# A change to a kernel

A Trainium2 kernel in raw Bass. Each change is traced through the code before it is run; then its result is given, and at the end why.

## The inputs

From the reference program:

~~~python
D_MODEL = 1024
BATCH = 1
SEQ = 256
DEPTH = 2
GRID_W = 64
CTX_LEN = 256
BRANCH_WIDTH = D_MODEL // 2
N_BRANCH = 3
HEAD_DIM = 64
NA_HEADS = BRANCH_WIDTH // HEAD_DIM
NA_KH_MAX = 8
NA_KW = 16
ROPE_THETA = 10000.0
NEG_INF = -1e30
POOL_WINDOWS = (2, 4, 8, 16)
POOL_GROUPS = len(POOL_WINDOWS)
POOL_GROUP_DIM = BRANCH_WIDTH // POOL_GROUPS
HY_ORDER = 2
HY_SHORT = 3
HY_EMB_DIM = 33
HY_FILTER_HIDDEN = 64
HY_MIN_DECAY = math.log(1e-2) / 0.3
HY_MAX_DECAY = math.log(1e-2) / 1.5
N_EXPERTS = 16
N_GROUPS = 4
EXPERTS_PER_GROUP = N_EXPERTS // N_GROUPS
TOP_K = 2
EXPERT_FF = D_MODEL // 2
N_MOD = 6
RMS_EPS = 1e-6
POOL_OFF = 3 * BRANCH_WIDTH
HY_OFF = POOL_OFF + BRANCH_WIDTH
GATE_OFF = HY_OFF + (HY_ORDER + 1) * BRANCH_WIDTH
IN_WIDTH = GATE_OFF + N_BRANCH * D_MODEL
kernel_name = 'hybrid_natten_pool_hyena_moe_dit'
~~~

The reference program's inputs, by name, type and shape:

~~~text
x: float32 [1, 256, 1024]
c: float32 [1, 1024]
ctx: float32 [1, 256, 1024]
c_ctx: float32 [1024]
norm1_g: float32 [2, 1024]
norm2_g: float32 [2, 1024]
w_mod: float32 [2, 1024, 6144]
b_mod: float32 [2, 6144]
w_in: float32 [2, 1024, 6656]
rpb: float32 [2, 8, 15, 31]
pool_w: float32 [2, 4, 128, 128]
pool_scale: float32 [2, 512]
hy_short_w: float32 [2, 3, 1536]
hy_short_b: float32 [2, 1536]
hy_w1: float32 [2, 33, 64]
hy_b1: float32 [2, 64]
hy_freq: float32 [2, 64]
hy_w2: float32 [2, 64, 64]
hy_b2: float32 [2, 64]
hy_w3: float32 [2, 64, 2048]
hy_skip: float32 [2, 2, 512]
w_branch: float32 [2, 3, 512, 1024]
w_out: float32 [2, 1024, 1024]
w_router: float32 [1024, 16]
router_bias: float32 [16]
w_gate_e: float32 [2, 16, 1024, 512]
w_up_e: float32 [2, 16, 1024, 512]
w_down_e: float32 [2, 16, 512, 1024]
final_g: float32 [1024]
~~~

## The kernel

This version passes the check below. Parts that the changes do not touch are left out, as marked.

~~~python
from contextlib import ExitStack
import concourse.bass as bass
from concourse import mybir
P = 128
D = 1024
DK = D // P
SEQ = 256
CTX = 256
NT = SEQ + CTX
DEPTH = 2
BW = D // 2
BK = BW // P
HEADS = 8
DH = 64
GRID = 64
KW = 16
E_N = 16
FF = 512
FK = FF // P
N_MOD = 6
MOD_T = N_MOD * DK
NTAP = 3
HY_H = 64
HY_E = 33
HY_O = 2
EPS = 1e-6
RPB_W = 2 * KW - 1
# ... lines 28 to 30 left out
ALU = mybir.AluOpType
ACT = mybir.ActivationFunctionType
AX = mybir.AxisListType
RS = 3
RW = 2048
WS = 4
AHEAD = 2
MOD_C = 24
MOD_G = MOD_C // 2
MOD_FIRST = 4
MOD_EARLY, MOD_MID, MOD_LATE = 5, 8, 10
IN_C = 14
MERGE_C = 18
OUT_C = 4
EXP_C = 6 * E_N
CAP = [128, 64]
XS = 6
XH = 3
X_DVE = 1536
HALVES = 2 * (IN_C + 2 * MERGE_C // 3 + OUT_C)
C_G1, C_G2, C_BMOD = 0, 8, 16
C_PS = C_BMOD + MOD_T
C_TAP = C_PS + BK
C_SB = C_TAP + NTAP * 12
C_SKIP = C_SB + 12
C_FILT = C_SKIP + HY_O * BK
C_N = C_FILT + 3
IN_ORDER = [8, 9, 10, 11, 12, 13, 6, 7, 0, 1, 2, 3, 4, 5]
# ... lines 59 to 61 left out
POOL_PAD = 8
POOL_L = SEQ + 2 * POOL_PAD
TWO_PI = 6.283185307179586
def build(nc, a, out):
    ctx = ExitStack()
    with ctx:
        def sb(name, shape, dt=F32):
            return ctx.enter_context(nc.sbuf_tensor(name, shape, dt))
        def sem(name):
            return ctx.enter_context(nc.semaphore(name))
        def sems(name, n=DEPTH):
            return [sem(f"{name}{i}") for i in range(n)]
        def both(name):
            return [sem(name)] * DEPTH
        def tcols(l):
            return NT if l == 0 else SEQ
        def streams(l):
            return 2 if l == 0 else 1
        h_rows = [nc.dram_tensor(f"h_rows{l}", [NT, D], F32).ap() for l in range(DEPTH)]
        y_rows = [nc.dram_tensor(f"y_rows{l}", [E_N * tcols(l), D], F32).ap() for l in range(DEPTH)]
        slot_tok = [nc.dram_tensor(f"slot_tok{l}", [E_N * NT, 1], F32).ap() for l in range(DEPTH)]
# ... lines 83 to 93 left out
        earlier = sb("earlier", [P, 16])
# ... lines 95 to 102 left out
        cc = sb("cc", [P, 3, DK * 2])
        poolw = sb("poolw", [P, BK, P])
        rbias = sb("rbias", [P, E_N])
        mods = sb("mods", [P, MOD_T, 2])
# ... lines 107 to 109 left out
        MIX = 22528
        mix = sb("mix", [P, MIX])
        def area(o, n):
            assert o + n <= MIX
            return mix[:, o:o + n]
        ys = area(0, 6144).rearrange("p (n c t) -> p n c t", n=3, c=BK)
        qT = ys[:, 0]
        ys_pool = ys[:, 1]
        hv = ys[:, 2]
        kT = area(6144, 2048).rearrange("p (c t) -> p c t", c=BK)
# ... lines 120 to 142 left out
        ps_b = work[:, 1152:1152 + 2 * POOL_L].rearrange("p (s t) -> p s t", s=2)
        ypool = work[:, 2048:4096].rearrange("p (c t) -> p c t", c=BK)
        zt = work[:, 0:1024].rearrange("p (j c) -> p j c", j=2)
        hy_y = work[:, 1024:3072].rearrange("p (f c) -> p f c", f=4)
# ... lines 147 to 187 left out
        bank = [ctx.enter_context(nc.psum_tensor(f"bank{i}", [P, 512], F32)) for i in range(8)]
# ... lines 189 to 193 left out
        w_l = sem("weight_half_split")
        w_u = sem("weight_half_used")
# ... lines 196 to 205 left out
        m_co = both("mod_columns_ready")
        m_tk = both("mod_columns_taken")
        m_d = both("mod_ready")
        n_sq = sem("norm_squares")
# ... lines 210 to 215 left out
        j_c = sems("conv_centre")
        j_d = sems("proj_taken_dve")
        j_a = sems("proj_taken_act")
        pw_pe = both("pool_products")
# ... lines 220 to 296 left out
        def mbank(l, g):
            return bank[(4 if l and g < MOD_EARLY else 5) + g % 2]
# ... lines 299 to 301 left out
        def win(l, c):
            return a["w_in"][l].rearrange("(k p) n -> p k n", p=P)[:, :, c * 256:(c + 1) * 256]
# ... lines 304 to 316 left out
        def rview(slot, k):
            return ring[:, slot, :].rearrange("p (k n) -> p k n", k=k)
        def merge_chunk(m):
            n, r = divmod(m, DK)
            return 6 * n + 3 * (r // 4) + 2 * (r % 4 // 2)
        def mod_after(l):
            return MOD_AFTER_0 if l == 0 else MOD_AFTER_1
# ... lines 324 to 343 left out
        def half_at(l, q):
            return at_of[("in", l, q // 2)] if q < 2 * IN_C else at_of[("merge", l, 0)]
        def fill(l, where):
            k = 2 // streams(l)
            return (k, 2 * k, k)[where]
        halves_to = [2 * sum(split_c[:i + 1]) for i in range(len(order))]
        direct_to = [i + 1 - sum(split_c[:i + 1]) for i in range(len(order))]
        def gate_up_chunk(l, s, i):
            n = (4, 8)[l]
            return i if s == 0 else n + (s - 1) * (n + n // 2) + i
        def down_chunk(l, s, i):
            n = (4, 8)[l]
            return gate_up_chunk(l, min(s + 1, EXP_C // (n + n // 2) - 1), n) + i if s + 1 < EXP_C // (n + n // 2) \
                else EXP_C - n // 2 + i
        def expert_chunk(l):
            pieces = {}
            for e in range(E_N):
                s, x, n = (e, 0, 1) if l == 0 else (e // 2, e % 2, 2)
                for h in range(2):
                    pieces[gate_up_chunk(l, s, n * h + x)] = ("w_gate_e", e, h)
                    pieces[gate_up_chunk(l, s, n * (2 + h) + x)] = ("w_up_e", e, h)
                    pieces[down_chunk(l, s, n * h + x)] = ("w_down_e", e, h)
            return [pieces[c] for c in range(EXP_C)]
        def full_at(idx):
            return 16 * (idx // RS + 1)
# ... lines 369 to 371 left out
        def _(sp):
# ... lines 373 to 375 left out
            def slot_free(at):
                at -= RS
                if at < 0:
                    return
                for l in range(DEPTH):
                    if at < before_experts[l] <= at + RS:
                        c = EXP_C - RS + (at + RS) % RS
                        sp.wait_ge(x_wd, EXP_C * l + c + 1)
                        sp.wait_ge(x_wp, EXP_C * l + c + 1)
                        return
                ring_free(at)
            def ring_free(at):
                if split_c[at]:
                    sp.wait_ge(w_l, halves_to[at])
                else:
                    sp.wait_ge(ring_used, direct_to[at])
# ... lines 392 to 408 left out
            def tables(l):
                if l == 0:
                    for dst, name in ((dft_f[:], "dft_f"), (dft_z[:], "dft_z"), (dft_i[:], "dft_i"), (edge[:], "edge"), (earlier[:], "earlier"),
                                      (nyq[:], "nyq"), (slot0[:], "slot0"), (tok_id[:], "tok_id"),
                                      (par[1][:], "par1"), (fin_g[:], "fin_g"), (rbias[:], "router_bias")):
                        sp.dma_start(dst, a[name]).then_inc(s_ldl[l], 16)
                else:
                    sp.wait_ge(z_x[l - 1], 16 * l)
                for dst, src in ((w3s, a["hy_w3"][l]), (decay, a["decay"]), (fz, a["filter_in"]),
                                 (fw1, a["hy_w1"][l]), (fw2, a["hy_w2"][l]),
                                 (poolw[:], a["pool_w"][l].rearrange("g c d -> c g d"))):
                    sp.dma_start(dst, src).then_inc(s_ldl[l], 16)
            for l in range(DEPTH):
# ... lines 422 to 444 left out
                with sp.If(most > CAP[l]):
                    X = CAP[0] // CAP[l]
# ... lines 447 to 467 left out
        def _(pool):
            for l in range(DEPTH):
                T = tcols(l)
                nt = T // P
                def trail(q, slot, x, raw):
                    pool.wait_ge(w_h, q + 1)
                    pool.tensor_tensor(w_lo[:, slot], rview(raw, 8)[:, :, x * P:(x + 1) * P],
                                       w_hi[:, slot].bitcast(F32), ALU.subtract).then_inc(w_l, 1)
# ... lines 476 to 510 left out
                def split(c):
                    pool.wait_ge(x_wh, c + 1)
                    if c >= XH:
                        pool.wait_ge(x_u, c - XH + 1)
                    pool.tensor_tensor(xlo[c % XH][:, X_DVE:2048], xraw[0][c % XS][:, X_DVE:2048],
                                       xhi[c % XH][:, X_DVE:2048].bitcast(F32), ALU.subtract).then_inc(x_wp, 1)
                def splits(cs):
                    if l == 0:
                        for c in cs:
                            split(c)
# ... lines 521 to 523 left out
                def gather(e, dst, done):
                    pool.indirect_dma_start(
                        out=dst, out_offset=None, in_=h_rows[l][0:tcols(l), :],
                        in_offset=bass.IndirectOffsetOnAxis(ap=e, axis=0)).then_inc(done, 16)
                def store(s):
                    pool.wait_ge(x_ya[l], 16 * l + s + 1)
                    pool.wait_ge(x_yd[l], 16 * l + s + 1)
                    pool.dma_start(y_rows[l][s * P:(s + 1) * P, :], yb[:, s % 2, :]).then_inc(x_st[l][s % 2], 16)
                NS = E_N * CAP[l] // P
# ... lines 533 to 552 left out
                def combine(rows):
                    for j in range(nt):
                        for i in range(2):
                            pool.indirect_dma_start(
                                out=(fa if i == 0 else fb)[:, j, :], out_offset=None, in_=y_rows[l][0:rows, :],
                                in_offset=bass.IndirectOffsetOnAxis(ap=didx[:, i, j:j + 1], axis=0)
                            ).then_inc(z_g[j], 16)
# ... lines 560 to 574 left out
        def _(pe):
            mm = nc.tensor.matmul
            tp = nc.tensor.transpose
            def norm_pe(inst, cols):
                for k in range(DK):
                    pe.wait_ge(n_sq, inst * DK + k + 1)
                    mm(bank[7][:, 0:cols], ones, sqb[:, k % 2, 0:cols], start=k == 0, stop=k == DK - 1
                       ).then_inc(n_mm, 1)
            def mm3(dst, stat, mov, start, stop):
                first = mm(dst, stat[0], mov[0], start=start, stop=False)
                mm(dst, stat[1], mov[0], start=False, stop=False)
                return first, mm(dst, stat[0], mov[1], start=False, stop=stop)
            def mod_columns(l, g):
                pe.wait_ge(m_ev[l], 12 * l + g + 1)
                for c in range(4):
                    last = mm(mbank(l, g)[:, 2 * c:2 * c + 2], mrow[:, g % 2, c * P:(c + 1) * P], sel2[:],
                              start=True, stop=True)
                last.then_inc(m_co[l], 1)
            def mod(l, g):
                if g >= 2:
                    pe.wait_ge(m_tk[l], 12 * l + g - 1)
                for h in range(2):
                    at = at_of[("mod", l, 2 * g + h)]
                    pe.wait_ge(ring_full[at % RS], full_at(at))
                    for k in range(4):
                        last = mm(mbank(l, g)[32 * k:32 * k + 32, :], csil[:, 4 * h + k, :],
                                  rview(at % RS, 4)[:, k, :], start=h == 0, stop=h == 1)
                    last.then_inc(ring_used, 1)
                ends = [e - 1 for e in ((MOD_FIRST, MOD_G) if l == 0 else (MOD_EARLY, MOD_MID, MOD_LATE, MOD_G))]
                if g and g - 1 not in ends:
                    mod_columns(l, g - 1)
                if g in ends:
                    mod_columns(l, g)
# ... lines 608 to 612 left out
            for l in range(DEPTH):
                T = tcols(l)
                S = streams(l)
                q0 = l * HALVES
                def w_part(slot, k):
                    return w_hi[:, slot, k, :], w_lo[:, slot, k, :]
                def h_part(k, c0, c1):
                    return h_hi[:, k, c0:c1], h_lo[:, k, c0:c1]
                def filters(o):
                    if o:
                        pe.wait_ge(f_d[l], 8 * l + 5)
                    for i in range(2):
                        for j in range(2):
                            last = mm(fbank[2 * i + j][:], fhid[0:HY_H, 2, j * P:(j + 1) * P],
                                      w3s[:, (2 * o + i) * BW:(2 * o + i + 1) * BW], start=True, stop=True)
                    last.then_inc(f_p[l], 1)
                def spectra_a(o):
                    pe.wait_ge(f_d[l], 8 * l + 3 + 3 * o)
                    for j in range(2):
                        mm(bank[7][:], ones, fabs_[:, j, :], start=j == 0, stop=j == 1)
                    for f in range(2):
                        for j in range(2):
                            mm(bank[2 + f][:], dft_f[:, j, f * P:(f + 1) * P], fpm[:, 0, j, :],
                               start=j == 0, stop=j == 1)
                    for j in range(2):
                        last = mm(bank[4][0:1, :], nyq[:, j:j + 1], fpm[:, 0, j, :], start=j == 0, stop=j == 1)
                    last.then_inc(f_p[l], 1)
                def spectra_b(o):
                    pe.wait_ge(f_d[l], 8 * l + 4 + 3 * o)
                    for f in range(2):
                        for j in range(2):
                            last = mm(bank[2 + f][:], dft_f[:, j, (2 + f) * P:(3 + f) * P], fpm[:, 1, j, :],
                                      start=j == 0, stop=j == 1)
                    last.then_inc(f_p[l], 1)
                def filter_part(g):
                    if g == 0:
                        pe.wait_ge(s_ldl[l], 16 * (17 if l == 0 else 6))
                        mm(bank[2][0:HY_H, 0:SEQ], fw1, fz, start=True, stop=True).then_inc(f_p[l], 1)
                    elif g == 2:
                        pe.wait_ge(f_a[l], 2 * l + 1)
                        mm(bank[3][0:HY_H, 0:SEQ], fw2, fhid[0:HY_H, 1, :], start=True, stop=True
                           ).then_inc(f_p[l], 1)
                    elif g == 3:
                        pe.wait_ge(f_a[l], 2 * l + 2)
                        filters(0)
                    elif g == 7:
                        filters(1)
                    elif g in (5, 9):
                        spectra_a(g // 9)
                    elif g in (6, 10):
                        spectra_b(g // 10)
                if l:
                    norm_pe(2 * l, NT)
                    for g in range(MOD_MID, MOD_LATE):
                        mod(l, g)
                def proj_tile(g):
                    cols = NT if g >= 20 else T
                    b = bank[g % 2 if g < 12 else g % 4 if g < 16 else 6 + g % 2]
                    pe.wait_ge(w_l, q0 + g + 1)
                    for k in range(DK):
                        if g == 0:
                            pe.wait_ge(h_l, 2 * DK * l + k + 1)
                        first, last = mm3(b[:, 0:cols], w_part(g % WS, k), h_part(k, 0, cols), k == 0, k == DK - 1)
                        if g and k == 0:
                            first.then_inc(w_u, 1)
                    last.then_inc(j_pe[l], 1)
                def value_tile(i, j):
                    pe.wait_ge(w_l, q0 + 24 + 2 * i + 2)
                    for k in range(DK):
                        w = [v[:, 2 * i:2 * i + 2, k, :] for v in (w_hi, w_lo)]
                        first, last = mm3(bank[6 + j % 2][:, 0:256].rearrange("p (x n) -> p x n", x=2),
                                          h_part(k, j * P, (j + 1) * P), w, k == 0, k == DK - 1)
                        if j + k == 0:
                            first.then_inc(w_u, 2 if i else 1)
                    last.then_inc(j_pe[l], 1)
                done = [0]
                def fill_tiles(n):
                    for u in range(done[0], done[0] + n):
                        if u >= 2:
                            pe.wait_ge(j_a[l], u - 1)
                        if u < 8:
                            proj_tile(16 + u)
                        else:
                            value_tile((u - 8) // 4, u % 4)
                    done[0] += n
                for g in range(16):
                    if g in (14, 15):
                        pe.wait_ge(f_d[l], 8 * l + 8)
                    elif g >= 2:
                        pe.wait_ge(j_d[l], g - 1)
                    proj_tile(g)
                    filter_part(g)
                    if g in mod_after(l):
                        mod(l, mod_after(l)[g])
                pe.wait_ge(j_d[l], 16)
                for c in range(BK):
                    mm(bank[4 + c][:, 0:T], poolw[:, c, :], ypool[:, c, 0:T], start=True, stop=True
                       ).then_inc(pw_pe[l], 1)
                pe.wait_ge(pw_a[l], 4 * l + BK)
                n = 0
                for o in range(HY_O):
                    for s in range(S):
                        if n:
                            pe.wait_ge(y_z[l], BK * n)
                        pe.wait_ge(y_fo[l], 8 * l + 2 * n + 2)
                        for j in range(2):
                            for c in range(BK):
                                last = tp(bank[4 + j][:, c * P:(c + 1) * P], hy_f[:, j, c, :], ident)
                            last.then_inc(y_tp[l], 1)
                        fill_tiles(fill(l, 0))
                        pe.wait_ge(y_zt[l], 2 * n + 2)
                        for f in (0, 2, 1, 3):
                            mm(bank[f][:], dft_z[:, f * P:(f + 1) * P], zt[:, f // 2, :], start=True, stop=True
                               ).then_inc(y_f[l], 1)
                        fill_tiles(fill(l, 1))
                        pe.wait_ge(y_m[l], 2 * n + 2)
                        for c in range(BK):
                            for i in range(2):
                                for f in range(2):
                                    last = mm(bank[4 + c // 2][:, c % 2 * SEQ + i * P:c % 2 * SEQ + (i + 1) * P],
                                              hy_y[:, 2 * i + f, c * P:(c + 1) * P], dft_i[:, 2 * i + f, :],
                                              start=f == 0, stop=f == 1)
                            last.then_inc(y_i[l], 1)
                        fill_tiles(fill(l, 2))
                        n += 1
                pe.wait_ge(j_pe[l], 32)
                pe.nop().then_inc(w_u, 2)
                for i, src in enumerate((qT, kT)):
                    for c in range(BK):
                        u = i * BK + c
                        if u >= 2:
                            pe.wait_ge(r_d[l], 8 * l + u - 1)
                        elif u == 0:
                            pe.wait_ge(y_z[l], 2 * S * BK)
                            pe.wait_ge(j_a[l], 16)
                        mm(bank[6 + u % 2][:, 0:SEQ], perm, src[:, c, 0:SEQ], start=True, stop=True
                           ).then_inc(r_pe[l], 1)
                pe.wait_ge(r_d[l], 8 * l + 8)
                units = units_of[l]
                U = len(units)
                def scores(h):
                    c, p0 = h // 2, (h % 2) * DH
                    rows = slice(p0, p0 + DH)
                    for i, (x, s) in enumerate(units):
                        u = h * U + i
                        if h >= deep[l]:
                            pe.wait_ge(a_ex[l], u - deep[l] * U + 1)
                        b = bank[h % deep[l] * U + i]
                        if s == 0:
                            mm(b[:, 0:SEQ], qrot[rows, c, x * P:(x + 1) * P], krot[rows, c, :], start=True, stop=True)
                            last = mm(b[:, SEQ:NT], qT[rows, c, x * P:(x + 1) * P], kT[rows, c, SEQ:NT],
                                      start=True, stop=True)
                        else:
                            last = mm(b[:, 0:SEQ], qT[rows, c, SEQ + x * P:SEQ + (x + 1) * P], kT[rows, c, SEQ:NT],
                                      start=True, stop=True)
                        last.then_inc(a_sc[l], 1)
                def transposes(h):
                    if h:
                        pe.wait_ge(a_ev[l], (U // 2 + 1) * h)
                    for i, (x, s) in enumerate(units):
                        pe.wait_ge(a_nm[l], h * U + i + 1)
                        for k in range(4 if s == 0 else 2):
                            b = bank[4 + (k // 2 if s == 0 else 2)]
                            col = (k % 2) * SEQ + x * P
                            last = tp(b[:, col:col + P], prob[:, h % deep[l] * U + i, k * P:(k + 1) * P], ident)
                        if x == 1:
                            last.then_inc(a_tr[l], 1)
# ... lines 780 to 808 left out
                        def gate(carry):
                            for k in range(DK):
                                first, last = mm3(bank[m % 2][:, 0:T], w_part(m % WS, k), h_part(k, 0, T),
                                                  k == 0, k == DK - 1)
                                if k == 0 and carry is not None:
                                    first.then_inc(carry, 1)
                            last.then_inc(g_pe[l], 1)
                        def branch(carry):
                            for k in range(BK):
                                last = mm(bank[2 + m % 2][:, 0:T], rview(bslot, 4)[:, k, r * P:(r + 1) * P],
                                          ys[:, bass.ds(n, 1), k, 0:T], start=k == 0, stop=k == BK - 1)
                                if k == 0 and carry is not None:
                                    last.then_inc(carry, 1)
                            last.then_inc(g_pe[l], 1)
# ... lines 823 to 847 left out
                def next_mod(g0, g1):
                    if l + 1 < DEPTH:
                        for g in range(g0, g1):
                            mod(l + 1, g)
# ... lines 852 to 882 left out
                if l + 1 < DEPTH:
                    pe.wait_ge(m_tk[l + 1], MOD_G * (l + 1) + MOD_EARLY)
                pe.wait_ge(t_ev[l], 8 * l + 2 * nt)
                NS = E_N * CAP[l] // P
                M = CAP[l]
                def rows_t(e):
                    pe.wait_ge(x_g[l][e % 2], 128 * l + 16 * (e // 2 + 1))
                    if e:
                        pe.wait_ge(x_ha[l], 16 * l + e)
                        pe.wait_ge(x_hd[l], 16 * l + e)
                    for i in range(2):
                        for k in range(4):
                            last = tp(bank[i][:, k * P:(k + 1) * P], hg[:, e % 2, (4 * i + k) * P:(4 * i + k + 1) * P],
                                      ident)
                    last.then_inc(x_tr[l], 1)
                def taken(c):
                    pe.wait_ge(x_wh, c + 1)
                    pe.wait_ge(x_wd, c + 1)
                    pe.wait_ge(x_wp, c + 1)
                def landed(c):
                    pe.wait_ge(x_full[c % XS], 16 * (EXP_C // XS * l + c // XS + 1))
# ... lines 904 to 929 left out
                def hidden_t(s):
                    pe.wait_ge(x_hid[l], 16 * l + s + 1)
                    for k in range(FK):
                        last = tp(bank[4][:, k * P:(k + 1) * P], hid[:, s % 2, k * P:(k + 1) * P], ident)
                    last.then_inc(x_ht[l], 1)
# ... lines 935 to 976 left out
                with pe.If(most > CAP[l]):
                    X = CAP[0] // CAP[l]
# ... lines 979 to 1018 left out
                if l + 1 < DEPTH:
                    pe.wait_ge(x_ya[l], 16 * l + NS)
                    pe.wait_ge(x_yd[l], 16 * l + NS)
                    for g in range(MOD_EARLY, MOD_MID):
                        mod(l + 1, g)
                    pe.wait_ge(m_tk[l + 1], MOD_G * (l + 1) + MOD_MID)
                pe.wait_ge(z_f[l], 4 * l + nt)
                pe.wait_ge(x_ya[l], 16 * l + NS)
# ... lines 1027 to 1040 left out
        def _(act):
            A = nc.scalar.activation
            def norm_act_root(inst, cols, nstream):
                if inst:
                    l = (inst - 1) // 2
                    act.wait_ge(o_d[l] if inst % 2 else z_x[l], 8 * nstream if inst % 2 else 16 * (l + 1))
                for k in range(DK):
                    if k >= 2:
                        act.wait_ge(n_mm, inst * DK + k - 1)
                    A(sqb[:, k % 2, 0:cols], xT[:, k, 0:cols], ACT.Square).then_inc(n_sq, 1)
                act.wait_ge(n_a, inst + 1)
                A(nrm[:, 1, 0:cols], nrm[:, 0, 0:cols], ACT.Sqrt).then_inc(n_s, 1)
            def norm_act_scale(inst, cols, nstream):
                for k in range(DK):
                    act.wait_ge(n_x, inst * DK + k + 1)
                    if inst == 4:
                        A(hT[:, k, 0:cols], hT[:, k, 0:cols], ACT.Identity, scale=fin_g[:, k:k + 1]).then_inc(n_h, 1)
                        continue
                    w = inst % 2
                    for s in range(nstream):
                        v = hT[:, k, s * SEQ:(s + 1) * SEQ]
                        last = A(v, v, ACT.Identity, scale=gs[:, w, k, s:s + 1],
                                 bias=mods[:, 3 * w * DK + k, s:s + 1])
                    last.then_inc(n_h, 1)
                    if w == 0:
                        act.wait_ge(n_h, inst * DK + k + 1)
                        A(h_hi[:, k, :], hT[:, k, :], ACT.Copy).then_inc(h_h, 1)
            def norm_act(inst, cols, nstream):
                norm_act_root(inst, cols, nstream)
                norm_act_scale(inst, cols, nstream)
            def mod_rows(l, g):
                act.wait_ge(ring_used, direct_to[at_of[("mod", l, 2 * g + 1)]])
                if g >= 2:
                    act.wait_ge(m_co[l], 12 * l + g - 1)
                A(mrow[:, g % 2, :], mbank(l, g)[:, :], ACT.Copy).then_inc(m_ev[l], 1)
            def mod_take(l, g):
                act.wait_ge(m_co[l], 12 * l + g + 1)
                dst = mods_next if g < MOD_MID else mods
                for m in range(4):
                    last = A(dst[:, 4 * g + m, :], mbank(l, g)[:, 2 * m:2 * m + 2], ACT.Identity,
                             bias=par[l][:, C_BMOD + 4 * g + m:C_BMOD + 4 * g + m + 1])
                last.then_inc(m_tk[l], 1)
            def mod_next(l, g0, g1):
                if l >= DEPTH:
                    return
                for g in range(g0, g1):
                    mod_rows(l, g)
                    if g not in (0, MOD_EARLY, MOD_MID, MOD_LATE):
                        mod_take(l, g - 1)
                    if g + 1 in (MOD_EARLY, MOD_MID, MOD_LATE, MOD_G):
                        mod_take(l, g)
            act.wait_ge(s_ld, 16 * 5)
            A(cc[:, 1, :], cc[:, 0, :], ACT.Exp, scale=-1.0).then_inc(s_ce, 1)
            norm_act_root(0, NT, 2)
            for g in range(MOD_FIRST):
                mod_rows(0, g)
            for l in range(DEPTH):
                T = tcols(l)
                S = streams(l)
                pc = par[l]
                q0 = l * HALVES
                def lead(q, slot, x, raw, full):
                    act.wait_ge(ring_full[raw], full)
                    if not isinstance(q, int) or q >= WS:
                        act.wait_ge(w_u, q - (WS - 1))
                    A(w_hi[:, slot], rview(raw, 8)[:, :, x * P:(x + 1) * P], ACT.Copy).then_inc(w_h, 1)
                def lead_in(q):
                    at = half_at(l, q)
                    lead(q0 + q, q % WS, q % 2, at % RS, full_at(at))
                for q in range(AHEAD):
                    lead_in(q)
                if l:
                    norm_act_root(2 * l, NT, 2)
                    mod_next(l, MOD_MID, MOD_LATE)
                act.wait_ge(m_d[l], 2 * l + 1)
                norm_act_scale(2 * l, NT, 2)
                for g in range(12):
                    lead_in(g + AHEAD)
                    act.wait_ge(j_pe[l], g + 1)
                    dst = hv[:, g, 0:T] if g < 4 else hx[:, (g - 4) // 4, g % 4, 0:T]
                    A(dst, bank[g % 2][:, 0:T], ACT.Identity, scale=pc[:, C_TAP + 12 + g:C_TAP + 13 + g],
                      bias=pc[:, C_SB + g:C_SB + g + 1]).then_inc(j_c[l], 1)
                    if g in (0, 2):
                        act.wait_ge(f_d[l], 8 * l + 1 + g // 2)
                        A(fhid[0:HY_H, 1 + g // 2, :], fhid[0:HY_H, 0, :], ACT.Sin).then_inc(f_a[l], 1)
                    if g in mod_after(l):
                        if l == 0:
                            mod_rows(l, mod_after(l)[g])
                        else:
                            mod_next(l, mod_after(l)[g], mod_after(l)[g] + 1)
                for g in range(12, 16):
                    lead_in(g + AHEAD)
                for c in range(BK):
                    act.wait_ge(pw_pe[l], 4 * l + c + 1)
                    A(ys_pool[:, c, 0:T], bank[4 + c][:, 0:T], ACT.Copy, scale=pc[:, C_PS + c:C_PS + c + 1]
                      ).then_inc(pw_a[l], 1)
                done = [16]
                def take_tiles(n):
                    for g in range(done[0], done[0] + n):
                        if g < 24:
                            lead_in(g + AHEAD)
                        elif g % 4 == 0:
                            for x in range(2):
                                lead_in(26 + (g - 24) // 2 + x)
                        act.wait_ge(j_pe[l], g + 1)
                        b = bank[6 + g % 2]
                        if g < 20:
                            A(qT[:, g - 16, 0:T], b[:, 0:T], ACT.Copy, scale=DH ** -0.5).then_inc(j_a[l], 1)
                        elif g < 24:
                            A(kT[:, g - 20, :], b[:, :], ACT.Copy).then_inc(j_a[l], 1)
                        else:
                            h, j = divmod(g - 24, 4)
                            A(vtok[:, j, h * 256:(h + 1) * 256], b[:, 0:256], ACT.Copy).then_inc(j_a[l], 1)
                    done[0] += n
                for n in range(2 * S):
                    if n:
                        act.wait_ge(y_f[l], 4 * n)
                    for j in range(2):
                        act.wait_ge(y_tp[l], 2 * n + j + 1)
                        A(zt[:, j, :], bank[4 + j][:, :], ACT.Copy).then_inc(y_zt[l], 1)
                    take_tiles(sum(fill(l, w) for w in range(3)))
                units = units_of[l]
                U = len(units)
                def exps(h):
                    for i, (x, s) in enumerate(units):
                        act.wait_ge(a_mx[l], h * U + i + 1)
                        if h >= deep[l]:
                            act.wait_ge(a_tr[l], (U // 2) * (h - deep[l]) + s + 1)
                        w = NT if s == 0 else SEQ
                        v = h % deep[l] * U + i
                        A(prob[:, v, 0:w], bank[v][:, 0:w], ACT.Exp, bias=pstat[:, v, 0:1],
                          accum_out=pstat[:, v, 1:2]).then_inc(a_ex[l], 1)
                def evac(h):
                    act.wait_ge(a_tr[l], (U // 2) * h + 1)
                    if h >= 2:
                        act.wait_ge(a_pv[l], h - 1)
                    A(pT_s[:, h % 2, 0:2, :], bank[4][:, :].rearrange("p (k t) -> p k t", k=2), ACT.Copy
                      ).then_inc(a_ev[l], 1)
                    A(pT_s[:, h % 2, 2:4, :], bank[5][:, :].rearrange("p (k t) -> p k t", k=2), ACT.Copy
                      ).then_inc(a_ev[l], 1)
                    if S == 2:
                        act.wait_ge(a_tr[l], 2 * h + 2)
                        A(pT_s[:, h % 2, 4:6, :], bank[6][:, :].rearrange("p (k t) -> p k t", k=2), ACT.Copy
                          ).then_inc(a_ev[l], 1)
                def attended(h):
                    act.wait_ge(a_pv[l], h + 1)
                    c, p0 = h // 2, (h % 2) * DH
                    A(qT[p0:p0 + DH, c, 0:T], bank[7][p0:p0 + DH, 0:T], ACT.Copy).then_inc(a_o[l], 1)
                act.wait_ge(y_z[l], 2 * S * BK)
                exps(0)
# ... lines 1191 to 1200 left out
                with act.Fori(0, 3) as n:
                    for m in range(DK):
# ... lines 1203 to 1206 left out
                        act.wait_ge(g_d[l], n * DK + (m + 1))
                        A(gate_t[:, m % 2, 0:T], bank[m % 2][:, 0:T], ACT.Tanh, scale=0.5).then_inc(g_t[l], 1)
                act.wait_ge(g_pe[l], 3 * 2 * DK)
                for k in range(DK):
                    act.wait_ge(g_d[l], 2 + 2 * DK + k + 1)
                    A(h_hi[:, k, 0:T], merged[:, k, 0:T], ACT.Copy).then_inc(h_h, 1)
                for m in range(AHEAD, DK):
                    at = at_of[("out", l, m // 2)]
# ... lines 1215 to 1220 left out
                act.wait_ge(q_lg[l], 2 * l + 1)
                A(logit[:, 0:T], bank[7][0:E_N, 0:T], ACT.Copy).then_inc(q_ex[l], 1)
                act.wait_ge(q_lg[l], 2 * l + 2)
                A(rt[:, 1, 0:nt * E_N], bank[6][:, 0:nt * E_N], ACT.Exp, scale=-1.0).then_inc(q_ex[l], 1)
                for j in range(nt):
                    for i in range(2):
                        act.wait_ge(t_pe[l], 8 * l + 2 * j + i + 1)
                        A(htok[:, j, :].rearrange("p (k b x) -> p b x k", k=DK, b=DK)[:, 4 * i:4 * i + 4],
                          bank[2 * (j % 2) + i][:, :].rearrange("p (b x k) -> p b x k", b=4, k=DK), ACT.Copy
                          ).then_inc(t_ev[l], 1)
                mod_next(l + 1, 1, MOD_EARLY)
                def split(c):
                    act.wait_ge(x_full[c % XS], 16 * (c // XS + 1))
                    if c >= XH:
                        act.wait_ge(x_u, c - XH + 1)
                    A(xhi[c % XH], xraw[0][c % XS], ACT.Copy).then_inc(x_wh, 1)
                def splits(cs):
                    if l == 0:
                        for c in cs:
                            split(c)
                def rows_in(e):
                    act.wait_ge(x_tr[l], 16 * l + e + 1)
                    if l:
                        A(heT[:, 0, 0:4, :], bank[0][:, :].rearrange("p (k t) -> p k t", k=4), ACT.Copy
                          ).then_inc(x_ha[l], 1)
                        return
                    A(heT_hi[:, 0:4, :], bank[0][:, :].rearrange("p (k t) -> p k t", k=4), ACT.Copy).then_inc(x_hh, 1)
                    A(heT_hi[:, 4:8, :], bank[1][:, :].rearrange("p (k t) -> p k t", k=4), ACT.Copy).then_inc(x_ha[l], 1)
                def tanh(s):
                    act.wait_ge(x_u, EXP_C * l + gate_up_chunk(l, s, 2 * l + 1) + 1)
                    A(thb[:, s % 2, :], bank[2][:, :], ACT.Tanh, scale=0.5).then_inc(x_th[l], 1)
                def hid_in(s):
                    act.wait_ge(x_ht[l], 16 * l + s + 1)
                    A(hidT[:, 0, :, :] if l else hidT_hi, bank[4][:, :].rearrange("p (k t) -> p k t", k=4), ACT.Copy
                      ).then_inc(x_hte[l], 1)
                def y_out(s):
                    act.wait_ge(x_y[l], 16 * l + s + 1)
                    if s >= 2:
                        act.wait_ge(x_st[l][s % 2], 128 * l + 16 * (s // 2))
                    A(yb[:, s % 2, 0:512], bank[5][:, :], ACT.Copy).then_inc(x_ya[l], 1)
                NS = E_N * CAP[l] // P
                splits(range(XH))
# ... lines 1263 to 1280 left out
                with act.If(most > CAP[l]):
                    with act.Fori(0, (T // CAP[l] - 1) * NS) as b:
                        act.wait_ge(v_pe[l], b * 4 + 2)
                        A(thb[:, 0, :], bank[2][:, :], ACT.Tanh, scale=0.5).then_inc(v_a[l], 1)
                with act.Else():
                    act.nop()
                mod_next(l + 1, MOD_EARLY, MOD_MID)
                for j in range(nt):
                    act.wait_ge(z_g[j], 32 * (l + 1))
                    A(fa[:, j, :], fa[:, j, :], ACT.Copy, scale=wsel[:, 0, j:j + 1]).then_inc(z_s[l], 1)
            norm_act(4, SEQ, 1)
            for j in range(2):
                for i in range(2):
                    act.wait_ge(e_t, 2 * j + i + 1)
                    A(htok[:, j, i * 512:(i + 1) * 512], bank[2 * j + i][:, :], ACT.Copy).then_inc(e_c, 1)
        @block.vector
        def _(dve):
            V = nc.vector
            chain = [0]
            def link(ins, n=1):
                chain[0] += n
                ins.then_inc(dve_c, 1)
                dve.wait_ge(dve_c, chain[0])
            def norm_dve(inst, cols):
                norm_dve_root(inst, cols)
                norm_dve_scale(inst, cols)
            def norm_dve_root(inst, cols):
                dve.wait_ge(n_mm, (inst + 1) * DK)
                V.tensor_scalar(nrm[:, 0, 0:cols], bank[7][:, 0:cols], 1.0 / D, EPS, ALU.mult, ALU.add).then_inc(n_a, 1)
                dve.wait_ge(n_s, inst + 1)
                link(V.reciprocal(nrm[:, 2, 0:cols], nrm[:, 1, 0:cols]))
                link(V.tensor_tensor(nrm[:, 3, 0:cols], nrm[:, 2, 0:cols], nrm[:, 2, 0:cols], ALU.mult))
                link(V.scalar_tensor_tensor(nrm[:, 3, 0:cols], nrm[:, 0, 0:cols], -0.5, nrm[:, 3, 0:cols],
                                            ALU.mult, ALU.mult))
                link(V.scalar_tensor_tensor(nrm[:, 1, 0:cols], nrm[:, 3, 0:cols], 1.5, nrm[:, 2, 0:cols],
                                            ALU.add, ALU.mult))
            def norm_dve_scale(inst, cols):
                lag = 2 if inst in (0, 2) else 0
                for k in range(DK + lag):
                    if k < DK:
                        V.tensor_tensor(hT[:, k, 0:cols], xT[:, k, 0:cols], nrm[:, 1, 0:cols], ALU.mult
                                        ).then_inc(n_x, 1)
                    if lag and k >= lag:
                        trail_h(k - lag, 8 * inst, hT, cols)
            def trail_h(k, before, src, cols):
                dve.wait_ge(h_h, before + k + 1)
                V.tensor_tensor(h_lo[:, k, 0:cols], src[:, k, 0:cols], h_hi[:, k, 0:cols].bitcast(F32), ALU.subtract
                                ).then_inc(h_l, 1)
            def mod_take(l, g):
                dve.wait_ge(m_co[l], 12 * l + g + 1)
                V.tensor_tensor(mods[:, 4 * g:4 * g + 4, :],
                                bank[5 + g % 2][:, 0:8].rearrange("p (m s) -> p m s", s=2),
                                par[l][:, C_BMOD + 4 * g:C_BMOD + 4 * g + 4].unsqueeze(2).to_broadcast([P, 4, 2]),
                                ALU.add).then_inc(m_tk[l], 1)
            def gains(l, w):
                for s in range(2):
                    last = V.scalar_tensor_tensor(gs[:, w, :, s], mods[:, (3 * w + 1) * DK:(3 * w + 2) * DK, s], 1.0,
                                                  par[l][:, C_G1 + 8 * w:C_G1 + 8 * w + 8], ALU.add, ALU.mult)
                return last
            def mod_first(l):
                for g in range(MOD_FIRST):
                    mod_take(l, g)
                dve.wait_ge(m_tk[l], 12 * l + MOD_FIRST)
                gains(l, 0).then_inc(m_d[l], 1)
            dve.wait_ge(s_ce, 1)
# ... lines 1346 to 1352 left out
            for l in range(DEPTH):
                T = tcols(l)
                S = streams(l)
                pc = par[l]
                fc = [pc[0:HY_H, C_FILT + i:C_FILT + i + 1] for i in range(3)]
                def angle(i):
                    dve.wait_ge(f_p[l], 8 * l + i + 1)
# ... lines 1360 to 1384 left out
                def normed_a(o):
                    dve.wait_ge(f_p[l], 8 * l + 4 + 3 * o)
                    link(V.reciprocal(fnorm, bank[7][:, :]))
                    V.tensor_tensor(spec[:, o, 0, :], bank[2][:, :], fnorm, ALU.mult)
                    V.tensor_tensor(spec[:, o, 1, :], bank[3][:, :], fnorm, ALU.mult).then_inc(f_d[l], 1)
                def normed_b(o):
                    dve.wait_ge(f_p[l], 8 * l + 5 + 3 * o)
                    V.tensor_tensor(spec[:, o, 2, :], bank[2][:, :], fnorm, ALU.mult)
                    link(V.tensor_tensor(spec[:, o, 3, :], bank[3][:, :], fnorm, ALU.mult))
                    V.tensor_tensor(spec[0:1, o, 2, :], bank[4][0:1, :], fnorm[0:1, :], ALU.mult).then_inc(f_d[l], 1)
                def filter_part(g):
                    if g in (0, 2):
                        angle(g // 2)
                    elif g in (3, 7):
                        taps(g // 7)
                    elif g in (5, 9):
                        normed_a(g // 9)
                    elif g in (6, 10):
                        normed_b(g // 10)
# ... lines 1404 to 1406 left out
                for g in range(12):
# ... lines 1408 to 1410 left out
                    src = bank[g % 2][:, 0:T].rearrange("p (s t) -> p s t", t=SEQ)
                    link(V.scalar_tensor_tensor(dst[:, :, 1:SEQ], src[:, :, 0:SEQ - 1], pc[:, C_TAP + g:C_TAP + g + 1],
                                                dst[:, :, 1:SEQ], ALU.mult, ALU.add))
                    V.scalar_tensor_tensor(dst[:, :, 0:SEQ - 1], src[:, :, 1:SEQ],
                                           pc[:, C_TAP + 24 + g:C_TAP + 25 + g], dst[:, :, 0:SEQ - 1],
                                           ALU.mult, ALU.add).then_inc(j_d[l], 1)
                    filter_part(g)
                    if l == 0 and mod_after(l).get(g, 0) > MOD_FIRST:
                        mod_take(l, mod_after(l)[g] - 1)
                if l == 0:
                    mod_take(l, MOD_G - 1)
                dve.wait_ge(m_tk[l], MOD_G * (l + 1))
                gains(l, 1)
                V.tensor_scalar(half_gate[:], mods[:, 2 * DK:3 * DK, :], 0.5, None, ALU.mult).then_inc(m_d[l], 1)
                link(V.memset(up[:, :, 0:POOL_PAD], 0.0))
                link(V.memset(up[:, :, POOL_PAD + SEQ:POOL_L], 0.0))
                for c in range(BK):
# ... lines 1428 to 1439 left out
                    for s in range(S):
                        for x, t in ((0, 0), (8, SEQ - 8)):
                            v = src[:, s, POOL_PAD + t:POOL_PAD + t + 8]
                            link(V.tensor_tensor(v, v, edge[:, c, x:x + 8], ALU.mult))
                    V.scalar_tensor_tensor(ypool[:, c, 0:T].rearrange("p (s t) -> p s t", t=SEQ),
                                           src[:, 0:S, POOL_PAD:POOL_PAD + SEQ], 1.0 / (2 << c),
                                           up[:, 0:S, POOL_PAD:POOL_PAD + SEQ], ALU.mult, ALU.subtract
                                           ).then_inc(j_d[l], 1)
                    dve.wait_ge(j_d[l], 12 + c + 1)
                dve.wait_ge(pw_a[l], 4 * l + BK)
                n = 0
                for o in range(HY_O):
                    for s in range(S):
# ... lines 1453 to 1474 left out
                        for h in range(2):
# ... lines 1476 to 1484 left out
                            for c in range(2):
                                sk = C_SKIP + o * BK + 2 * h + c
                                last = V.scalar_tensor_tensor(y[:, c, :], z[:, c, :], pc[:, sk:sk + 1], y[:, c, :],
                                                              ALU.mult, ALU.add)
                                last.then_inc(dve_c, 1) if c == 0 else link(last, 2)
# ... lines 1490 to 1503 left out
                U = len(units)
                def maxes(h):
# ... lines 1506 to 1510 left out
                    for i, (x, s) in enumerate(units):
# ... lines 1512 to 1520 left out
                        if h >= deep[l]:
                            dve.wait_ge(a_nm[l], (h - deep[l]) * U + i + 1)
                        V.tensor_reduce(pstat[:, k, 0:1], b[:, 0:w], AX.X, ALU.max, negate=True).then_inc(a_mx[l], 1)
                def probs(h):
                    for i, (x, s) in enumerate(units):
                        dve.wait_ge(a_ex[l], h * U + i + 1)
                        w = NT if s == 0 else SEQ
                        k = h % deep[l] * U + i
                        link(V.reciprocal(pstat[:, k, 2:3], pstat[:, k, 1:2]))
                        V.tensor_scalar(prob[:, k, 0:w], prob[:, k, 0:w], pstat[:, k, 2:3], None, ALU.mult
                                        ).then_inc(a_nm[l], 1)
# ... lines 1532 to 1564 left out
                NE = nt * E_N
                G4 = nt * 4
                def r16(i):
                    return rt[:, i, 0:NE]
                def r4(i):
                    return rt[:, i, 0:NE].rearrange("p (g k) -> p g k", k=4)
                def r1(i):
                    return rt[:, i, 0:G4]
                def rje(i):
                    return rt[:, i, 0:NE].rearrange("p (j e) -> p j e", e=E_N)
# ... lines 1575 to 1626 left out
                def split(c):
                    dve.wait_ge(x_wh, c + 1)
                    if c >= XH:
                        dve.wait_ge(x_u, c - XH + 1)
                    V.tensor_tensor(xlo[c % XH][:, 0:X_DVE], xraw[0][c % XS][:, 0:X_DVE],
                                    xhi[c % XH][:, 0:X_DVE].bitcast(F32), ALU.subtract).then_inc(x_wd, 1)
                def splits(cs):
                    if l == 0:
                        for c in cs:
                            split(c)
                dve.wait_ge(q_tt[l], l + 1)
                V.tensor_copy(tidx[:], bank[6][:, 64:128]).then_inc(q_ti[l], 1)
                def rows_in(e):
                    if l:
                        dve.wait_ge(x_tr[l], 16 * l + e + 1)
                        V.tensor_copy(heT[:, 0, 4:8, :], bank[1][:, :].rearrange("p (k t) -> p k t", k=4)
                                      ).then_inc(x_hd[l], 1)
                        return
                    dve.wait_ge(x_hh, e + 1)
                    V.tensor_tensor(heT_lo[:, 0:4, :], bank[0][:, :].rearrange("p (k t) -> p k t", k=4),
                                    heT_hi[:, 0:4, :].bitcast(F32), ALU.subtract)
                    dve.wait_ge(x_ha[l], e + 1)
                    V.tensor_tensor(heT_lo[:, 4:8, :], bank[1][:, :].rearrange("p (k t) -> p k t", k=4),
                                    heT_hi[:, 4:8, :].bitcast(F32), ALU.subtract).then_inc(x_hd[l], 1)
                def silu(s):
                    t = thb[:, s % 2, :]
                    dve.wait_ge(x_th[l], 16 * l + s + 1)
                    V.scalar_tensor_tensor(t, t, 1.0, bank[2][:, :], ALU.add, ALU.mult).then_inc(x_th2[l], 1)
                def hidden(s):
                    dve.wait_ge(x_th2[l], 16 * l + s + 1)
                    dve.wait_ge(x_u, EXP_C * l + gate_up_chunk(l, s, 4 * l + 3) + 1)
                    V.tensor_tensor(hid[:, s % 2, :].rearrange("p (k x) -> p x k", k=FK),
                                    thb[:, s % 2, :].rearrange("p (x k) -> p x k", k=FK),
                                    bank[3][:, :].rearrange("p (x k) -> p x k", k=FK), ALU.mult).then_inc(x_hid[l], 1)
                def hid_in(s):
                    if l == 0:
                        dve.wait_ge(x_hte[l], 2 * s + 1)
                        V.tensor_tensor(hidT_lo, bank[4][:, :].rearrange("p (k t) -> p k t", k=4),
                                        hidT_hi.bitcast(F32), ALU.subtract).then_inc(x_hte[l], 1)
                def y_out(s):
                    dve.wait_ge(x_y[l], 16 * l + s + 1)
                    if s >= 2:
                        dve.wait_ge(x_st[l][s % 2], 128 * l + 16 * (s // 2))
                    V.tensor_copy(yb[:, s % 2, 512:1024], bank[6][:, :]).then_inc(x_yd[l], 1)
                NS = E_N * CAP[l] // P
# ... lines 1672 to 1725 left out
                if l + 1 < DEPTH:
                    dve.wait_ge(m_tk[l + 1], MOD_G * (l + 1) + MOD_MID)
                    link(V.tensor_copy(mods[:, 0:4 * MOD_MID, :], mods_next[:, 0:4 * MOD_MID, :]))
                    gains(l + 1, 0).then_inc(m_d[l + 1], 1)
            norm_dve(4, SEQ)
def shape_constants():
# ... lines 1732 to 1771 left out
    c["colmask"] = np.tile(np.where(ok, 0.0, -1e30), (2, 1))
# ... lines 1773 to 1792 left out
def kernel(x, c, ctx, c_ctx, norm1_g, norm2_g, w_mod, b_mod, w_in, rpb, pool_w, pool_scale,
# ... lines 1794 to 1798 left out
    def cols(v):
        return np.asarray(v).reshape(-1, P).T
# ... lines 1801 to 1826 left out
    for name, v in data.items():
        v = np.ascontiguousarray(v)
        arrays[f"in_{name}"] = v
        aps[name] = nc.dram_tensor(f"in_{name}", v.shape, mybir.dt.from_np(v.dtype), kind="ExternalInput").ap()
    out = nc.dram_tensor("out", (1, SEQ, D), F32, kind="ExternalOutput").ap()
# ... lines 1832 to 1835 left out
~~~

## The check

Each version is built for the chip and then run in the instruction-level simulator with its race detector on. The run must end, and the outputs must be finite and agree with the reference within bounds. A version can fail by a data race, a semaphore race, a deadlock, NaN or inf, wrong values, a read of memory that it has not written, or a refusal by the build. The simulator fills memory that was never written with NaN and refuses most reads of bytes that still belong to an earlier tile. The race detector takes semaphore waits and drains, with what follows from them, as order. Queue order serves between TensorE's matmuls and transposes, except in the row-tile case below; on another engine it does not order a compute instruction's write after an earlier compute instruction's read, whatever the distance. It also counts as data races, when nothing orders them, two engines on one PSUM bank and 32-partition quadrant, reads included; two matmuls from different row tiles of one tiling mode into one bank and quadrant; and two Pool instructions in which different Q7 cores both read or both write the same 16 partitions, the cores being counted from each operand's start partition. A wait on an engine's compute instruction covers its earlier compute instructions. Most reads of SBUF or PSUM bytes last written under another tensor's name are refused, padding included.

## Change 1, to the kernel above

~~~diff
--- before.py
+++ after.py
@@ -704,9 +704,11 @@
                     filter_part(g)
                     if g in mod_after(l):
                         mod(l, mod_after(l)[g])
-                pe.wait_ge(j_d[l], 16)
+                pe.wait_ge(m_tk[l], MOD_G * (l + 1))
+                fill_tiles(fill(l, 0))
                 for c in range(BK):
-                    mm(bank[4 + c][:, 0:T], poolw[:, c, :], ypool[:, c, 0:T], start=True, stop=True
+                    pe.wait_ge(j_d[l], 12 + c + 1)
+                    mm(bank[c][:, 0:T], poolw[:, c, :], ypool[:, c, 0:T], start=True, stop=True
                        ).then_inc(pw_pe[l], 1)
                 pe.wait_ge(pw_a[l], 4 * l + BK)
                 n = 0
@@ -719,7 +721,8 @@
                             for c in range(BK):
                                 last = tp(bank[4 + j][:, c * P:(c + 1) * P], hy_f[:, j, c, :], ident)
                             last.then_inc(y_tp[l], 1)
-                        fill_tiles(fill(l, 0))
+                        if n:
+                            fill_tiles(fill(l, 0))
                         pe.wait_ge(y_zt[l], 2 * n + 2)
                         for f in (0, 2, 1, 3):
                             mm(bank[f][:], dft_z[:, f * P:(f + 1) * P], zt[:, f // 2, :], start=True, stop=True
@@ -1132,7 +1135,7 @@
                     lead_in(g + AHEAD)
                 for c in range(BK):
                     act.wait_ge(pw_pe[l], 4 * l + c + 1)
-                    A(ys_pool[:, c, 0:T], bank[4 + c][:, 0:T], ACT.Copy, scale=pc[:, C_PS + c:C_PS + c + 1]
+                    A(ys_pool[:, c, 0:T], bank[c][:, 0:T], ACT.Copy, scale=pc[:, C_PS + c:C_PS + c + 1]
                       ).then_inc(pw_a[l], 1)
                 done = [16]
                 def take_tiles(n):
~~~

### Trace

1. The diff, hunk by hunk.
   - PE: `pe.wait_ge(j_d[l], 16)` becomes `pe.wait_ge(m_tk[l], MOD_G * (l + 1))`, and the first `fill_tiles(fill(l, 0))` moves here (banks 6/7, `w_l`, `w_u`, `j_pe`).
   - PE: each pool matmul waits `j_d` at 13, 14, 15, 16 and writes `bank[c]` instead of `bank[4 + c]`.
   - PE: the fill inside the Hyena loop runs only when `n` is nonzero.
   - ACT: the pool copy reads `bank[c]`.

2. Fill counts. Layer 0 has S=2, k=1, so fills are (1,2,1); layer 1 has (2,4,2). The early call issues u=0 (layer 0) or u=0,1 (layer 1), and the skipped n=0 call removes the same number. Totals stay 16 and `j_pe` still reaches 32. Neither u=0 nor u=1 meets the `u >= 2` wait on `j_a`.

3. Can the early tiles get their weights? `proj_tile(16)` and `(17)` need `w_l` at q0+17 and q0+18. ACT runs `lead_in(g + AHEAD)` for g=12..15, halves 14..17, before its pool copies. Half 17 waits `w_u >= q0+14`, given by tile 14's first matmul. The old order already had ACT pass these leads before any fill, so no new cycle arises there. Tile 18 still needs ACT's `take_tiles`, after the `zt` copies; PE issues the transposes before u=2 in both layers.

4. Does the `m_tk` wait hang? Layer 0: DVE takes group 11 after its 12-tile loop, needing only modulation columns issued in PE's earlier loop. DVE itself waits `MOD_G * (l + 1)` before the pool work. Layer 1: ACT does the takes inside g<12, ahead of its pool copies. Values 12 and 24 are reachable without the moved fill.

5. Are banks 6 and 7 free? `mbank` ends on 5 + g%2, so group 11 sits in bank 6. The old `j_d` at 16 implied its release; the `m_tk` wait now states it, and ACT's row reads precede the columns through `m_ev`. Bank 7 last held `spectra_a(1)`; `normed_a(1)` reads it before `f_d` reaches 8l+8, which PE awaited at g=14. Both banks are free.

6. Is `bank[c]` free for pool matmul c? Tiles 12..15 wrote `bank[g % 4]`, banks 0..3, and DVE consumes them to build the pool input. Its load from the bank is in left-out lines, but the final op of chunk c increments `j_d` to 13+c, and a wait on it covers DVE's earlier instructions. So bank 0 is overwritten only after chunk 0, while DVE may be on bank 1: distinct banks, so no `PSUM_COLLISION` as the Trainium skill's PSUM page describes it. ACT does not read tiles 12..15. Filter data in banks 2 and 3 ended by `f_d` 8l+8.

7. Do later users of the banks stay ordered? PE waits `pw_a` at 4l+4 before the transposes, so ACT has read banks 0..3 before the DFT matmuls overwrite them. Banks 4 and 5 now receive transposes with no pool product before them; bank 5's modulation is covered by `m_tk`, bank 4's Nyquist row by `f_d`, and layer 1's early groups by `m_tk`.

8. Operands now overlap in time. PE reads `ypool[:, c]` while DVE writes `ypool[:, c + 1]`: disjoint 512-column pieces of work[2048:4096]. `ps_b` ends at 1152+544=1696, clear of it. ACT may write `ys_pool[:, 0]`, mix columns 2048..2559, while DVE is on chunk 1. Could `up` or the other pool sum alias that? Their definitions are left out. `ps_b` starts at work column 1152, twice 576, which leaves room for two 544-column buffers below it; nothing printed puts them in `ys_pool`. `hy_y` and `zt` overlap the work area but are written only after `pw_a` or the later transposes.

9. Semaphores. `j_d` is per layer with DVE as its increments' source; thresholds 13..16 follow its order. `pw_pe` and `pw_a` still rise by four. `w_u` reaches tile 16's count earlier, but tile 16's first matmul still follows tile 15's use of its slot on the in-order PE. Shapes are unchanged: 512 fp32 columns fill one bank, `start=True` resets each, and each contraction is 128 rows, so no row-tile pairing is added.

10. Weighing. No certain fault follows. The riskiest access is the pool matmul into `bank[c]` just after DVE used it; `pe.wait_ge(j_d[l], 12 + c + 1)` closes it. For bank 6 the new `m_tk` wait replaces the lost order. The remaining doubt is aliasing of unseen pool buffers with `ys_pool`. The forecast is a pass.

Verdict before the run: it passes the check (chance of passing: 87 in 100).

### Result

The version passed the check. It also gave the right result on a Trainium2 chip.

## Why change 1 passed

A near version failed with a data race:

~~~text
PsumBankConflict: PSUM bank conflict (core 0): PE WRITE(bank6) and the earlier DVE READ(bank6) both use PSUM bank 6, partitions 0-31, and nothing orders them: the earlier instruction is DVE instruction #109 and engine PE is only synchronized with DVE instructions through #107.
Prior Instruction I-10817 : DVE TensorTensor wait:S[mod_columns_ready]>=12 out=[dt.float32@mods_set+88:[[96, 128], [1, 8]]] in=[dt.float32@bank6_set:[[512, 128], [1, 8]], dt.float32@par0_set+60:[[127, 128], [1, 4], [0, 2]]] op=AluOpType.add  update:S[mod_columns_taken]++1
[cut]
~~~

From that version to this one:

~~~diff
--- before.py
+++ after.py
@@ -705,4 +705,5 @@
                     if g in mod_after(l):
                         mod(l, mod_after(l)[g])
+                pe.wait_ge(m_tk[l], MOD_G * (l + 1))
                 fill_tiles(fill(l, 0))
                 for c in range(BK):
~~~

The easiest place to break was bank 6. `fill_tiles(fill(l, 0))` now runs before the pool matmuls, and its first tile, `proj_tile(16)`, writes `bank[6 + g % 2]`, which is bank 6. Modulation group 11 uses the same bank, through `5 + g % 2`.

In layer 0 the last reader there is DVE's `mod_take(l, MOD_G - 1)`, after its 12-tile loop. The removed wait for `j_d` at 16 used to cover it. The new `pe.wait_ge(m_tk[l], MOD_G * (l + 1))` asks for 12 in layer 0, so PE starts the tile only after that read.

The near version differs only in lacking this line. Its message names that read: a DVE TensorTensor waiting `mod_columns_ready` at 12, reading eight columns of bank6 and writing mods at offset 88, which is 4 × 11 × 2. It says PE was synchronized with DVE only through #107, while the read is #109. The cut message gives the PE side only as PE WRITE(bank6), without its instruction; by the code it is tile 16, since PE's later writes to bank 6 follow its wait for `j_d` at 13, which covers that read.

The rule comes from the message and the Trainium skill's PSUM page: two engines on one bank and quadrant need an order.

Pool matmul c into `bank[c]` is ordered by its own wait, `12 + c + 1`, after DVE finishes chunk c.

The trace in hindsight. The forecast was right. Step 5 decided it: group 11 sits in bank 6, the old wait implied its release, and the new `m_tk` wait states it. The near version confirms that reading.

The recount holds: fills of 4 per pass in layer 0 over four passes and 8 in layer 1 over two, 16 each; `m_tk` at 12 and 24; `j_d` at 13 to 16; `ps_b` ending at 1696.

Steps 6 and 8 rested partly on left-out lines: DVE's bank reads for tiles 12 to 15, and the definitions of `up` and the other pool buffer. The pass settles both doubts for the simulator; the chip run gave the right result. The near version on a chip is not run.

To carry over. When matmul work is moved ahead of a wait, list every earlier reader of its PSUM banks, including readers of unrelated products, and find the wait that now covers each one.
